# A change to a kernel

A Trainium2 kernel in Tile. Each change is traced through the code before it is run; then its result is given, and at the end why.

## The inputs

From the reference program:

~~~python
D_MODEL = 1024
BATCH = 1
SEQ = 1024
DEPTH = 2
SC_GROUPS = 8
SC_WIDTH = 512
SC_WIDTH_CONV = 3
CF_GROUPS = 8
CF_WIDTH = 512
CF_WIDTH_CONV = 31
EV_IN = 3 * SC_WIDTH + 2 * CF_WIDTH
EV_OUT_IN = SC_WIDTH + CF_WIDTH
LRU_HEADS = 8
LRU_WIDTH = 512
LRU_BLOCK = LRU_WIDTH // LRU_HEADS
LRU_CONV = 4
LRU_C = 8.0
DIL_PATTERNS = ((128, 1), (512, 4), (2048, 16))
N_DIL_GROUPS = len(DIL_PATTERNS)
DIL_HEADS = 4
DIL_HEAD_DIM = 64
DIL_OUT = DIL_HEADS * DIL_HEAD_DIM
DIL_QKV = N_DIL_GROUPS * DIL_OUT
ATTN_BLOCK = 128
OD_IN = 2 * LRU_WIDTH + 3 * DIL_QKV
OD_OUT_IN = LRU_WIDTH + DIL_OUT
D_FF = 2816
FFN_CONV = 3
N_EVEN = (DEPTH + 1) // 2
N_ODD = DEPTH // 2
EPS = 1e-6
kernel_name = "hybrid_conv_lru_dilated_trunk"
_drawn_inputs = setup_inputs
def setup_inputs(seed: int = 0) -> dict:
    key = jax.random.key(seed)
    ks = iter(jax.random.split(key, 40))
    f32 = jnp.float32
    def nrm(shape, fan_in):
        return jax.random.normal(next(ks), shape, f32) * (fan_in ** -0.5)
    def gain(shape):
        return 1.0 + 0.05 * jax.random.normal(next(ks), shape, f32)
    def bias(shape):
        return 0.01 * jax.random.normal(next(ks), shape, f32)
    u = jax.random.uniform(next(ks), (N_ODD, LRU_WIDTH), f32, minval=0.9, maxval=0.999)
    a0 = u ** (1.0 / LRU_C)
    lam = jnp.log(a0) - jnp.log1p(-a0)
    return {
        "x": jax.random.normal(next(ks), (BATCH, SEQ, D_MODEL), f32),
        "mix_norm_g": gain((DEPTH, D_MODEL)),
        "ffn_norm_g": gain((DEPTH, D_MODEL)),
        "ev_w_in": nrm((N_EVEN, D_MODEL, EV_IN), D_MODEL),
        "ev_sc_conv_w": nrm((N_EVEN, SC_WIDTH_CONV, SC_WIDTH), SC_WIDTH_CONV),
        "ev_cf_conv_w": nrm((N_EVEN, CF_WIDTH_CONV, CF_WIDTH), CF_WIDTH_CONV),
        "ev_cf_conv_b": bias((N_EVEN, CF_WIDTH)),
        "ev_cf_ln_g": gain((N_EVEN, CF_WIDTH)),
        "ev_cf_ln_b": bias((N_EVEN, CF_WIDTH)),
        "ev_w_out": nrm((N_EVEN, EV_OUT_IN, D_MODEL), EV_OUT_IN),
        "od_w_in": nrm((N_ODD, D_MODEL, OD_IN), D_MODEL),
        "od_lru_conv_w": nrm((N_ODD, LRU_CONV, LRU_WIDTH), LRU_CONV),
        "od_lru_conv_b": bias((N_ODD, LRU_WIDTH)),
        "od_lru_wa": nrm((N_ODD, LRU_HEADS, LRU_BLOCK, LRU_BLOCK), LRU_BLOCK),
        "od_lru_ba": bias((N_ODD, LRU_WIDTH)),
        "od_lru_wx": nrm((N_ODD, LRU_HEADS, LRU_BLOCK, LRU_BLOCK), LRU_BLOCK),
        "od_lru_bx": bias((N_ODD, LRU_WIDTH)),
        "od_lru_lam": lam,
        "od_q_norm_g": gain((N_ODD, DIL_HEAD_DIM)),
        "od_k_norm_g": gain((N_ODD, DIL_HEAD_DIM)),
        "od_w_out": nrm((N_ODD, OD_OUT_IN, D_MODEL), OD_OUT_IN),
        "ffn_w_gate": nrm((DEPTH, D_MODEL, D_FF), D_MODEL),
        "ffn_w_up": nrm((DEPTH, D_MODEL, D_FF), D_MODEL),
        "ffn_conv_w": nrm((DEPTH, FFN_CONV, D_FF), FFN_CONV),
        "ffn_conv_b": bias((DEPTH, D_FF)),
        "ffn_w_down": nrm((DEPTH, D_FF, D_MODEL), D_FF),
    }
def setup_inputs(seed=0):
    import zlib
    import numpy as np
    out = dict(_drawn_inputs(seed))
    spreads = {}
    factors = {'ev_cf_conv_b': 4.472,
     'ev_cf_ln_b': 8.0,
     'od_lru_conv_b': 2.811,
     'od_lru_ba': 64.0,
     'od_lru_bx': 55.104,
     'od_q_norm_g': 8.0,
     'od_k_norm_g': 8.0,
     'ffn_conv_b': 8.0}
    for name, (base, spread) in spreads.items():
        noise = np.random.default_rng([zlib.crc32(name.encode()), seed]).standard_normal(out[name].shape)
        drawn = base * np.exp(spread * noise) if base else spread * noise
        out[name] = __import__('jax').numpy.asarray(drawn.astype(out[name].dtype))
    for name, factor in factors.items():
        out[name] = (out[name] * factor).astype(out[name].dtype)
    return out
~~~

## The kernel

This version passes the check below. Parts that the changes do not touch are left out, as marked.

~~~python
import math
from contextlib import ExitStack
import numpy as np
import concourse.bass as bass
import concourse.tile as tile
from concourse import mybir
from concourse._compat import with_exitstack
F32 = mybir.dt.float32
F32R = mybir.dt.float32r
AF = mybir.ActivationFunctionType
ALU = mybir.AluOpType
AX = mybir.AxisListType
P = 128
D = 1024
S = 1024
NT = S // P
KD = D // P
EPS = 1e-6
NEG = -1.0e30
DFF = 2816
NF = DFF // P
DIL = ((128, 1), (512, 4), (2048, 16))
NH = 4
DH = 64
_C = {}
# ... lines 26 to 33 left out
NPAR = _n
U_EVIN, U_EVOUT = 0, 20
U_F = (28, 28 + 66 + 26 + 6)
U_LRU = 28 + 66
U_QKV = U_LRU + 8
U_ODOUT = U_QKV + 18
NU = U_F[1] + 66
@with_exitstack
def trunk(ctx, tc, x, wpk, par, wgate, masks, ident, out):
    nc = tc.nc
    cpool = ctx.enter_context(tc.tile_pool(name="cpool", bufs=1))
    hpool = ctx.enter_context(tc.tile_pool(name="hpool", bufs=8))
    xpool = ctx.enter_context(tc.tile_pool(name="xpool", bufs=1))
    npool = ctx.enter_context(tc.tile_pool(name="npool", bufs=1))
    wpool = ctx.enter_context(tc.tile_pool(name="wpool", bufs=4))
    rpool = ctx.enter_context(tc.tile_pool(name="rpool", bufs=2))
    dpool = ctx.enter_context(tc.tile_pool(name="dpool", bufs=1, space=bass.MemoryType.DRAM))
    uid = [0]
    def nm(s):
        uid[0] += 1
        return f"{s}_{uid[0]}"
    def h_tile():
        return hpool.tile([P, 4, 512], F32R, tag="hT", name=nm("hT"))
    def g_tile(dt=F32):
        return E["g"].tile([P, 1024], dt, tag="g", name=nm("g"))
    def x_tile(slot, a=4, b=512):
        return xpool.tile([P, a, b], F32, tag=f"x{slot}", name=nm("x"))
    class X:
        def __init__(self, at):
            self.slots = at, at + 1
            self.t = [x_tile(i) for i in self.slots]
        def c(self, c, n=1):
            a = self.t[c // 4]
            return a[:, c % 4, :] if n == 1 else a[:, c % 4:c % 4 + n, :]
    E = {}
    def e_tile(dt=F32):
        return E["e"].tile([P, 1024], dt, tag="e", name=nm("e"))
    def mm_tile():
        return E["mm"].tile([P, 1024], F32, tag="mm", name=nm("mm"))
    def tr_tile(shape):
        return E["tr"](shape)
    def open_g(st):
        E["g"] = st.enter_context(tc.tile_pool(name=nm("gp"), bufs=8, reuse_waits="tile"))
    def open_e(st):
        E["e"] = st.enter_context(tc.tile_pool(name=nm("ep"), bufs=7, reuse_waits="tile"))
        E["t"] = lambda: e_tile()[:, 0:512]
    def t_tile():
        return E["t"]()
    def open_side(st):
        for key, bufs in (("hy", 2), ("r2", 2), ("tp", 2)):
            E[key] = st.enter_context(tc.tile_pool(name=nm(key + "p"), bufs=bufs, side="right", reuse_waits="tile"))
        E["t"] = lambda: E["tp"].tile([P, 512], F32, tag="tp", name=nm("tp"))
    def open_gate(st):
        for key, bufs in (("s", 6), ("ts", 4)):
            E[key] = st.enter_context(tc.tile_pool(name=nm(key + "p"), bufs=bufs, side="left", reuse_waits="tile"))
        open_tr(st, 2)
    def open_down(st):
        E["rd"] = st.enter_context(tc.tile_pool(name=nm("rdp"), bufs=8, side="left", reuse_waits="tile"))
        E["ud"] = st.enter_context(
            tc.tile_pool(name=nm("udp"), bufs=2, space=bass.MemoryType.PSUM, reuse_waits="tile"))
        E["tr"] = lambda shape: E["ud"].tile(shape, F32, tag="ud", name=nm("ud"))
    def hy_tile():
        return E["hy"].tile([P, 4, 512], F32R, tag="hy", name=nm("hy"))
    def hw_tile():
        return wpool.tile([P, 4, 512], F32R, tag="w", name=nm("w"))
    def u_tile():
        return E["u"].tile([P, 512], F32, tag="u", name=nm("u"))
    def open_psum(st, mm_bufs, tr_bufs):
        E["mm"] = st.enter_context(
            tc.tile_pool(name=nm("mmp"), bufs=mm_bufs, space=bass.MemoryType.PSUM, reuse_waits="tile"))
        open_tr(st, tr_bufs)
    def open_tr(st, tr_bufs):
        trp = st.enter_context(
            tc.tile_pool(name=nm("trp"), bufs=tr_bufs, space=bass.MemoryType.PSUM, reuse_waits="tile"))
        E["tr"] = lambda shape: trp.tile(shape, F32, tag="tr", name=nm("tr"))
    idt = cpool.tile([P, P], F32, name="idt")
    parm = cpool.tile([P, NPAR], F32, name="parm")
    msk = cpool.tile([P, 3, P], F32, name="msk")
    one1 = cpool.tile([P, P], F32, name="one1")
    nhalf = cpool.tile([P, 8], F32, name="nhalf")
    ecst = cpool.tile([P, 4], F32, name="ecst")
# ... lines 115 to 120 left out
    def raw_tile():
        return rpool.tile([P, 1024], F32, tag="raw", name=nm("raw"))
    def fetch(u):
        raw = raw_tile()
        nc.sync.dma_start(raw, wpk[u])
        return raw
    def w_pair():
        t = hw_tile().rearrange("p (a b) c -> p a (b c)", b=2)
        return t[:, 0, :], t[:, 1, :]
    last_lo = [None]
    def split(raw, alloc, parts=(slice(0, 1024),)):
        hi, lo = w_pair() if alloc is None else (alloc(), alloc())
        for p in parts:
            nc.scalar.copy(hi[:, p], raw[:, p])
            last_lo[0] = nc.vector.tensor_sub(lo[:, p], raw[:, p], hi[:, p].bitcast(F32))
        return hi, lo
    def load_w(u, alloc=None):
        raw = raws.pop(u) if u in raws else fetch(u)
        return split(raw, alloc, cuts) if u == U_EVIN else split(raw, alloc)
    xs = [X(2 * hf) for hf in range(2)]
# ... lines 141 to 148 left out
        hf, c = i // 4, 2 * (i % 4)
# ... lines 150 to 158 left out
    def pc(name, i=0):
        c = _C[name] + i
        return parm[:, c:c + 1]
    xscr = [dpool.tile([2, P, KD, 512], F32, name=f"xscr{i}") for i in range(3)]
    fscr = [dpool.tile([NF // 2, 7, P, 512], F32, name=f"fscr{i}") for i in range(2)]
    vscr = dpool.tile([2, S, 256], F32, name="vscr")
    ascr = dpool.tile([2, S, 8], F32, name="ascr")
    oscr = dpool.tile([2, P, 1024], F32, name="oscr")
    class Pair:
        def __init__(self):
            self.t = [[h_tile() for _ in range(2)] for _ in range(2)]
        def hi(self, k):
            return self.t[0][k // 4][:, k % 4, :]
        def lo(self, k):
            return self.t[1][k // 4][:, k % 4, :]
    def mm(o, l, r, st, sp):
        nc.tensor.matmul(o, lhsT=l, rhs=r, start=st, stop=sp)
    def colvec(sm, nt, scale):
        pv = tr_tile([P, nt])
        for T in range(nt):
            mm(pv[:, T:T + 1], sm[:, T * P:(T + 1) * P], one1[:, 0:1], True, True)
        rs = cpool.tile([P, nt], F32, tag=f"rs{nt}", bufs=4, name=nm("rs"))
        nc.vector.tensor_scalar(rs, pv, scale, EPS, ALU.mult, ALU.add)
        nc.gpsimd.tensor_tensor(rs, rs, nhalf[:, :nt], ALU.pow)
        return rs
    def diag(dg, rs, nt):
        for T in range(nt):
            nc.scalar.activation(dg[:, T * P:(T + 1) * P], idt, AF.Identity, scale=rs[:, T:T + 1])
    class Norm:
        def __init__(self, n, xs):
            self.n, self.xs, self.acc, self.rs, self.dg, self.br = n, xs, {}, {}, {}, None
        def gain(self, c):
            return pc("ng", 8 * self.n + c)
        def stat(self, hf, c):
            xk = self.xs[hf].c(c)
            if hf not in self.acc:
                self.acc[hf] = npool.tile([P, 512], F32, tag="acc", name=nm("acc"))
                nc.scalar.activation(self.acc[hf], xk, AF.Square)
            else:
                sq = t_tile()
                nc.scalar.activation(sq, xk, AF.Square)
                nc.vector.tensor_add(self.acc[hf], self.acc[hf], sq)
        def prep(self, hf):
            self.rs[hf] = rs = colvec(self.acc[hf], 4, 1.0 / D)
            self.dg[hf] = t_tile()
            diag(self.dg[hf], rs, 4)
        def spread(self, hf):
            ps = tr_tile([P, 512])
            mm(ps, one1, self.dg[hf][:, 0:512], True, True)
            if self.br is None:
                self.br = npool.tile([P, 1024], F32, tag="br", name=nm("br"))
            nc.scalar.copy(self.br[:, hf * 512:(hf + 1) * 512], ps)
        def part(self, hi, lo, src, scale=None):
            if scale is None:
                nc.scalar.copy(hi, src)
                nc.vector.tensor_sub(lo, src, hi.bitcast(F32))
            else:
                nc.scalar.activation(hi, src, AF.Identity, scale=scale)
                nc.vector.scalar_tensor_tensor(lo, src, scale, hi.bitcast(F32), ALU.mult, ALU.subtract)
    class Plain(Norm):
        def __init__(self, n, xs):
            super().__init__(n, xs)
            self.hT = [Pair(), None]
        def put(self, hf, c):
            if self.hT[hf] is None:
                self.hT[hf] = Pair()
            h = self.hT[hf]
            self.part(h.hi(c), h.lo(c), self.xs[hf].c(c), self.gain(c))
    class Fast(Norm):
        def __init__(self, n, xs):
            super().__init__(n, xs)
            self.op = {}
        def tiles(self, name):
            if name not in self.op:
                a = {"T1": hy_tile, "T2": hw_tile, "T3": hw_tile}.get(name, h_tile)
                self.op[name] = (a(), a())
            return self.op[name]
        def split(self, name, k, src, scale=None):
            hi, lo = self.tiles(name)
            self.part(hi[:, k, :], lo[:, k, :], src, scale)
        def put0(self, c):
            self.split("B11" if c < 4 else "B21", c % 4, self.xs[0].c(c), self.gain(c))
        def put1(self):
            x0, x1 = self.xs[0].c, self.xs[1].c
            for k in range(4):
                t1 = x1(k)
                self.stat(1, k)
                nc.vector.tensor_sub(t1, t1, x0(k))
                nc.scalar.activation(t1, t1, AF.Identity, scale=self.gain(k))
                self.split("T1", k, t1)
            yield
            for k in range(4):
                t2 = x1(k)
                nc.vector.scalar_tensor_tensor(t2, x1(4 + k), self.gain(4 + k), t2, ALU.mult, ALU.subtract)
                self.split("T2", k, t2)
            yield
            for k in range(4):
                self.split("B22", k, x1(4 + k), self.gain(4 + k))
                self.stat(1, 4 + k)
            yield
            for k in range(4):
                t3 = x0(k)
                nc.vector.scalar_tensor_tensor(t3, t3, self.gain(k), x1(k), ALU.mult, ALU.subtract)
                self.split("T3", k, t3)
            yield
            for k in range(4):
                t4 = x0(4 + k)
                nc.vector.scalar_tensor_tensor(t4, t4, self.gain(4 + k), x1(k), ALU.mult, ALU.subtract)
                self.split("T4", k, t4)
            yield
    def in_part(ps, w, hT, hf, hook):
        wh, wl = w
        h = hT[hf]
        o = ps[:, hf * 512:(hf + 1) * 512]
        for k in range(KD):
            hook(k)
            c = slice(k * P, (k + 1) * P)
            mm(o, wh[:, c], h.hi(k), k == 0, False)
            mm(o, wl[:, c], h.hi(k), False, False)
            mm(o, wh[:, c], h.lo(k), False, k == KD - 1)
    def in_full(ps, w, hT):
        wh, wl = w
        for k in range(KD):
            c = slice(k * P, (k + 1) * P)
            for hf in range(2):
                o = ps[:, hf * 512:(hf + 1) * 512]
                mm(o, wh[:, c], hT[hf].hi(k), k == 0, False)
                mm(o, wh[:, c], hT[hf].lo(k), False, False)
            for hf in range(2):
                o = ps[:, hf * 512:(hf + 1) * 512]
                mm(o, wl[:, c], hT[hf].hi(k), False, k == KD - 1)
    def in_first(units, norm, hooks):
        pss, ws = [], []
        for hf in range(2):
            for i, u in enumerate(units):
                if hf == 0:
                    ws.append(load_w(u))
                    pss.append(mm_tile())
                in_part(pss[i], ws[i], norm.hT, hf, lambda k: hooks.get((hf, i, k), lambda: None)())
        return pss
    def in_unit(u, hT):
        w = load_w(u)
        ps = mm_tile()
        in_full(ps, w, hT)
        return ps
    def out_pair(xs, hf, cp, parts):
        ps = mm_tile()
        n = len(parts)
        t = slice(hf * 512, (hf + 1) * 512)
        for i, ((ah, al), (wh, wl)) in enumerate(parts):
            for cc in range(2):
                c = slice((2 * cp + cc) * P, (2 * cp + cc + 1) * P)
                o = ps[:, cc * 512:(cc + 1) * 512]
                mm(o, wh[:, c], ah[:, t], i == 0, False)
                mm(o, wh[:, c], al[:, t], False, False)
                mm(o, wl[:, c], ah[:, t], False, i == n - 1)
        xv = xs[hf].c(2 * cp, 2)
        nc.vector.tensor_add(xv, xv, ps.rearrange("p (a b) -> p a b", a=2))
    def conv_rest(t, src, ws, n):
        for j in range(1, n):
            nc.vector.scalar_tensor_tensor(t[:, j:], src[:, :S - j], ws(n - 1 - j), t[:, j:], ALU.mult, ALU.add)
    def rows4():
        t = [h_tile().rearrange("p (a b) c -> p a (b c)", b=2) for _ in range(2)]
        return [t[j // 2][:, j % 2, :] for j in range(4)]
    def r_tile():
        return g_tile(F32R)
    def spill(xs, n):
        def f(hf, c):
            nc.sync.dma_start(xscr[n][hf, :, c, :], xs[hf].c(c))
        return f
    def early_gate(layer, f, alloc=None):
        raw = fetch(U_F[layer] + 2 * f)
        return (raw,) + split(raw, alloc)
    class Weights:
        def __init__(self, u, early=None):
            self.made = {}
            if early is None:
                gate = fetch(u)
            else:
                gate, hi, lo = early
                for name, c in (("A11", slice(0, 512)), ("A12", slice(512, 1024))):
                    self.made[name] = (hi[:, c], lo[:, c])
            up = E["r2"].tile([P, 1024], F32, tag="r2", name=nm("r2"))
            nc.sync.dma_start(up, wpk[u + 1])
            self.s = {"A11": gate[:, 0:512], "A12": gate[:, 512:1024],
                      "A21": up[:, 0:512], "A22": up[:, 512:1024]}
        SUMS = {"S1": ("A21", "A22", ALU.add), "S2": ("S1", "A11", ALU.subtract),
                "S4": ("A12", "S2", ALU.subtract), "S3": ("A21", "A11", ALU.subtract)}
        def get(self, name):
            if name not in self.s:
                a, b, op = self.SUMS[name]
                self.s[name] = E["ts"].tile([P, 512], F32, tag="ts", name=nm("ts"))
                nc.vector.tensor_tensor(self.s[name], self.s[a], self.s[b], op)
            if name in self.made:
                return self.made.pop(name)
            w = E["s"].tile([P, 2, 512], F32R, tag="s", name=nm("s"))
            nc.scalar.copy(w[:, 0, :], self.s[name])
            nc.vector.tensor_sub(w[:, 1, :], self.s[name], w[:, 0, :].bitcast(F32))
            return w[:, 0, :], w[:, 1, :]
    def product(bank, w, b, first):
        (wh, wl), (bh, bl) = w, b
        for k in range(4):
            c = slice(k * P, (k + 1) * P)
            for j, (l, r) in enumerate(((wh[:, c], bh), (wh[:, c], bl), (wl[:, c], bh))):
                nc.tensor.matmul(bank, lhsT=l, rhs=r[:, k, :], start=first and k + j == 0,
                                 stop=k == 3 and j == 2, skip_group_check=True)
    def gate_up(layer, f, norm, w, slots):
        w, op = w or Weights(U_F[layer] + 2 * f), norm.op
        X, Y, Z = u_tile(), u_tile(), u_tile()
        lo, hi = slice(0, 512), slice(512, 1024)
        v, late = {}, []
        def evac(fn):
            late.append(fn) if f < 2 else fn()
        def flush():
            while late:
                late.pop(0)()
        def first():
            wa = x_tile(slots[0])
            v["g"], v["s5"], v["s1"] = wa[:, 0:2, :].rearrange("p a b -> p (a b)"), wa[:, 2, :], wa[:, 3, :]
            nc.scalar.copy(v["s1"], X)
        def gate():
            wb = x_tile(slots[1])
            v["t"], v["d"] = wb[:, 0:2, :].rearrange("p a b -> p (a b)"), wb[:, 2, :]
            g, t = v["g"], v["t"]
            nc.vector.tensor_mul(g, g, norm.br)
            nc.scalar.activation(t, g, AF.Identity, bias=pc(f"fb{layer}", f), scale=pc(f"fw{layer}", 44 + f))
            conv_rest(t, g, lambda i: pc(f"fw{layer}", 22 * i + f), 3)
            nc.scalar.activation(t, t, AF.Silu)
            nc.vector.tensor_mul(t, t, norm.br)
        product(X, w.get("A11"), op["B11"], True)
        evac(first)
# ... lines 390 to 393 left out
        product(Z, w.get("S1"), op["T1"], True)
        evac(lambda: nc.scalar.copy(v["s5"], Z))
        yield
        flush()
# ... lines 398 to 413 left out
        product(X, w.get("A22"), op["T4"], False)
        fs = fscr[layer][f // 2]
        nc.vector.tensor_mul(a[:, hi], t[:, hi], s5)
        if f % 2 == 0:
# ... lines 418 to 432 left out
    def down(layer, xin, make, between):
        NK = NF // 2
        steps = [(l, k) for l in range(4) for k in range(NK)]
        kp, raw, ops = {}, {}, {}
        hk = {}
        def keep(k):
            if k not in kp:
                if k < 2:
                    hk[k] = h_tile().bitcast(F32)
                    kp[k] = hk[k][:, 0:2, :]
                else:
                    q = -(k // 2)
                    if q not in hk:
                        hk[q] = h_tile().bitcast(F32)
                    kp[k] = hk[q][:, 2 * (k % 2):2 * (k % 2) + 2, :]
            return kp[k]
        def load(i):
            l, k = steps[i]
            u = U_F[layer] + 44 + 2 * k
            fs = fscr[layer][k]
            def rd():
                return E["rd"].tile([P, 2, 512], F32, tag="rd", name=nm("rd"))
            def rr():
                return rpool.tile([P, 2, 512], F32, tag="raw", name=nm("raw"))
            def acts(j):
                b = hk[i][:, 2:4, :] if i < 2 else rr() if i < 4 else rd()
                nc.sync.dma_start(b, fs[j:j + 2].rearrange("s p c -> p s c"))
                return b
            if l == 0:
                w = keep(k)
                nc.sync.dma_start(w, wpk[u:u + 2, :, 0:512].rearrange("u p c -> p u c"))
                raw[i] = (w, acts(0))
            elif l == 1:
                w = rd()
                nc.sync.dma_start(w, wpk[u:u + 2, :, 512:1024].rearrange("u p c -> p u c"))
                raw[i] = (w, acts(2))
            elif l == 2:
                w = rd()
                nc.sync.dma_start(w[:, 0, :], wpk[u, :, 512:1024])
# ... lines 472 to 477 left out
        def operands(i):
            l, k = steps[i]
            r, kt = list(raw.pop(i)), kp[k]
            if l == 1:
# ... lines 482 to 484 left out
                nc.vector.tensor_sub(kt[:, 1, :], w[:, 1, :], kt[:, 1, :])
            elif l == 2:
                nc.vector.tensor_sub(kt[:, 0, :], kt[:, 0, :], r[0][:, 0, :])
                r[0] = kt
            al = h_tile if i == 0 else hy_tile if i % 3 == 1 else hw_tile
            hi, lo = al(), al()
            for j, src in enumerate(r):
                c = slice(2 * j, 2 * j + 2)
                nc.scalar.copy(hi[:, c, :], src)
                nc.vector.tensor_sub(lo[:, c, :], src, hi[:, c, :].bitcast(F32))
            ops[i] = (hi, lo)
        LA, LO = 4, 2
# ... lines 497 to 502 left out
        yield
        xs, done = [X(2 * hf) for hf in range(2)], None
        for hf, h in ((1, 0), (0, 0), (0, 1), (1, 1)):
            for c in (4 * h, 4 * h + 2):
                nc.sync.dma_start(xs[hf].c(c, 2), xin[hf, :, c:c + 2, :])
        M = 4
        bx = [E["tr"]([P, 512]) if m < 2 else u_tile() for m in range(M)]
        bz = [u_tile() for _ in range(M)]
        def times(bank, o, w, b, first):
            hi, lo = o
            for m in range(M):
                c = slice(m * P, (m + 1) * P)
                for j, (l, r) in enumerate(((hi, hi), (hi, lo), (lo, hi))):
                    nc.tensor.matmul(bank[m], lhsT=l[:, w, c], rhs=r[:, b, :], start=first and j == 0,
                                     stop=j == 2, skip_group_check=True)
        def to_x(hf, c, bank, op=ALU.add):
            v = xs[hf].c(c)
            nc.vector.tensor_tensor(v, v, bank, op)
        operands(1)
        for i, (l, k) in enumerate(steps):
# ... lines 523 to 527 left out
            if l == 3:
                if k == 3:
                    between(done)
                times(bz, o, 0, 1, k == 0)
            else:
# ... lines 533 to 538 left out
            if l == 0:
                for m in range(M):
                    to_x(1, m, bx[m])
                for m in range(M):
                    to_x(1, m, bz[m])
            elif l == 1:
                for m in range(M):
                    to_x(0, m, bx[m])
                for m in range(M):
                    to_x(0, 4 + m, bz[m], ALU.subtract)
            elif l == 2:
                done = make(xs)
                for m in range(M):
                    to_x(0, m, bz[m], ALU.subtract)
                    done(0, m)
                for m in range(M):
                    to_x(0, 4 + m, bx[m])
                    done(0, 4 + m)
                for m in range(M):
                    to_x(1, 4 + m, bx[m])
            else:
                for m in range(M):
                    done(1, m)
                for m in range(M):
                    to_x(1, 4 + m, bz[m], ALU.subtract)
                    done(1, 4 + m)
        yield
    def ffn(layer, norm, xin, make, between, st, early):
        st2 = ExitStack()
        E["u"] = st.enter_context(
            tc.tile_pool(name=nm("up"), bufs=6, space=bass.MemoryType.PSUM, reuse_waits="tile"))
        open_gate(st2)
        w = [Weights(U_F[layer] + 2 * f, early[f]) for f in range(2)]
        more = norm.put1()
        next(more)
        next(more)
        (l0, h0), (l1, h1) = norm.xs[0].slots, norm.xs[1].slots
        slots = (h1, h0), (l0, l1)
        gen = {f: gate_up(layer, f, norm, w[f] if f < 2 else None, slots[f % 2]) for f in range(NF)}
        order = [0, 0, 1, 1, 0, 1, 0, 0, 0, 1, 0, 1, 1]
        for f in range(2, NF):
            order += [f, f - 1] + [f] * 5
        order.append(NF - 1)
        for n, f in enumerate(order):
            if n in (5, 7, 9):
                next(more)
            elif n == 8:
                norm.prep(1)
            elif n == 10:
                norm.spread(1)
            next(gen[f])
            if n == len(order) - 6:
                d = down(layer, xin, make, between)
                next(d)
            elif n == len(order) - 3:
                next(d)
        st2.close()
        st3 = ExitStack()
        open_down(st3)
        next(d)
        st3.close()
        st.close()
    def mixer0(xs, norm, hooks):
        hT = norm.hT
        us, taps, ptaps = [], [], []
        NPT = 9
        def cf_evac(j, pa, pg):
            sg, t = e_tile(), g_tile()
            nc.vector.tensor_mul(sg, norm.br, pg)
            nc.scalar.activation(sg, sg, AF.Sigmoid)
            nc.vector.tensor_mul(sg, sg, norm.br)
            nc.vector.tensor_mul(t, sg, pa)
            u = e_tile()
            nc.scalar.activation(u, t, AF.Identity, bias=pc("cfb", j), scale=pc("cfw", 4 * 30 + j))
            us.append(u)
            def dve(s):
                return lambda: nc.vector.scalar_tensor_tensor(
                    u[:, s:], t[:, :S - s], pc("cfw", 4 * (30 - s) + j), u[:, s:], ALU.mult, ALU.add)
            box = {}
            def pool(s):
                def f():
                    w = pc("cfw", 4 * (30 - s) + j)
                    if s == 1:
                        box["a"] = g_tile()
                        nc.vector.memset(box["a"][:, 0:1], 0.0)
                        nc.scalar.activation(box["a"][:, 1:], t[:, :S - 1], AF.Identity, scale=w)
                    else:
                        tmp = e_tile()
                        nc.scalar.activation(tmp[:, s:], t[:, :S - s], AF.Identity, scale=w)
                        nc.gpsimd.dma_start(box["a"][:, s:], tmp[:, s:], accum_op=ALU.add)
                return f
# ... lines 630 to 632 left out
        def run(n, m):
            for _ in range(min(m, len(ptaps))):
                ptaps.pop(0)()
            for _ in range(min(n, len(taps))):
                taps.pop(0)()
# ... lines 638 to 651 left out
        for j in range(4):
            u = U_EVIN + 8 + 3 * j
            pcv = in_unit(u, hT)
            c = e_tile()
            nc.vector.tensor_mul(c, norm.br, pcv)
            nc.vector.tensor_mul(c, c, norm.br)
            run(6, 3)
            px = in_unit(u + 1, hT)
# ... lines 660 to 662 left out
            conv_rest(t, c, lambda i: pc("scw", 4 * i + j), 3)
            nc.vector.tensor_mul(t, t, norm.br)
            run(6, 3)
            pb = in_unit(u + 2, hT)
            nc.vector.tensor_mul(t, t, pb)
            ysc.append(split(t, r_tile))
            run(6, 3)
        run(1000, 1000)
        parts = [(ysc[k], load_w(U_EVOUT + k)) for k in range(4)]
        def out_sc(i):
            out_pair(xs, i // 4, i % 4, parts)
        def colsum(on, sm):
            ps = mm_tile()
            for hf in range(2):
                s = slice(hf * 512, (hf + 1) * 512)
                mm(ps[:, s], on, sm[:, s], True, True)
            return ps
# ... lines 680 to 705 left out
        for j in range(4):
            nc.vector.tensor_mul(us[j], us[j], pr)
            nc.scalar.activation(us[j], us[j], AF.Silu, bias=pc("lnb", j), scale=pc("lng", j))
            nc.scalar.copy(vh[j], us[j])
            nc.vector.tensor_sub(vl[j], us[j], vh[j].bitcast(F32))
            ycf.append((vh[j], vl[j]))
# ... lines 712 to 714 left out
    def lru(norm):
        hT = norm.hT
        lam = parm[:, _C["lam"]:_C["lam"] + 4]
        sp = cpool.tile([P, 4], F32, name="sp")
        ab = cpool.tile([P, 4], F32, name="ab")
        z = cpool.tile([P, 4], F32, name="zz")
        z2 = cpool.tile([P, 4], F32, name="z2")
        nc.vector.scalar_tensor_tensor(ab, lam, -1.0, lam, ALU.mult, ALU.min)
        nc.gpsimd.tensor_tensor(ab, ecst, ab, ALU.pow)
        nc.vector.tensor_scalar(z, ab, 2.0, None, ALU.add)
        nc.vector.reciprocal(z, z)
        nc.vector.tensor_mul(z, z, ab)
        nc.vector.tensor_mul(z2, z, z)
        nc.vector.tensor_scalar(sp, z2, 1.0 / 17.0, 1.0 / 15.0, ALU.mult, ALU.add)
        for n in (13, 11, 9, 7, 5, 3, 1):
            nc.vector.tensor_mul(sp, sp, z2)
            nc.vector.tensor_scalar(sp, sp, 1.0 / n, None, ALU.add)
        nc.vector.tensor_mul(sp, sp, z)
        nc.vector.tensor_scalar(ab, lam, -1.0, 0.0, ALU.mult, ALU.max)
        nc.vector.scalar_tensor_tensor(sp, sp, 2.0, ab, ALU.mult, ALU.add)
        nc.vector.tensor_scalar(sp, sp, 4.0, None, ALU.mult)
        graw = raw_tile()
        nc.sync.dma_start(graw, wgate)
        gh, gl = split(graw, lambda: e_tile(F32R))
        xca, ra = ([t[:, j, :] for t in (x_tile(i, 2, 1024), x_tile(i + 1, 2, 1024)) for j in range(2)] for i in (0, 2))
        def conv(j, px):
            xc = xca[j]
            xb = e_tile()
            nc.vector.tensor_mul(xb, norm.br, px)
            nc.scalar.activation(xc, xb, AF.Identity, bias=pc("lrb", j), scale=pc("lrw", 12 + j))
            conv_rest(xc, xb, lambda i: pc("lrw", 4 * i + j), 4)
            return xc, split(xc, lambda: e_tile(F32R))
# ... lines 747 to 764 left out
        def recip(r, ix, rc):
            for q in range(4):
                s = slice(q * 256, (q + 1) * 256)
                nc.vector.tensor_scalar(rc[:, s], r[:, s], 1.0, None, ALU.add)
                nc.vector.reciprocal(rc[:, s], rc[:, s])
        def scan(r, ix, rc):
            nc.scalar.activation(r, r, AF.Sqrt)
            nc.vector.scalar_tensor_tensor(r, r, 2.0, rc, ALU.mult, ALU.mult)
            nc.gpsimd.tensor_mul(ix, ix, r)
            nc.vector.tensor_scalar(rc, rc, 2.0, -1.0, ALU.mult, ALU.add)
            nc.vector.tensor_tensor_scan(r, rc, ix, 0.0, ALU.mult, ALU.add)
            return r
# ... lines 777 to 796 left out
    def attention(ys, norm1, st):
        hT = norm1.hT
        sp_ = st.enter_context(tc.tile_pool(name="attsb", bufs=2, reuse_waits="tile"))
        pS = st.enter_context(tc.tile_pool(name="pS", bufs=2, space=bass.MemoryType.PSUM, reuse_waits="tile"))
        pT_ = st.enter_context(tc.tile_pool(name="pT", bufs=2, space=bass.MemoryType.PSUM, reuse_waits="tile"))
        pM = st.enter_context(tc.tile_pool(name="pM", bufs=2, space=bass.MemoryType.PSUM, reuse_waits="tile"))
        def small(shape, tag, bufs=4, dt=F32):
            return sp_.tile(shape, dt, tag=tag, bufs=bufs, name=nm(tag))
        def pt_tile(shape):
            return pT_.tile(shape, F32, tag="pt", name=nm("pt"))
        def project(g, which, consume):
# ... lines 808 to 810 left out
            for tt in range(4):
                ps = pM.tile([P, 2, 256], F32, tag="pm", name=nm("pq"))
                for q in range(2):
                    T = 2 * tt + q
# ... lines 815 to 831 left out
        def undefer():
            while defer:
                defer.pop(0)()
        def rstd(T):
            return norm1.rs[T // 4][:, T % 4:T % 4 + 1]
        def scaled(tt, dv, ps):
            for q in range(2):
                nc.scalar.activation(dv[:, q, :], ps[:, q, :], AF.Identity, scale=rstd(2 * tt + q))
# ... lines 840 to 856 left out
                def turn():
                    qf = qn.rearrange("p a b -> p (a b)")
                    tp = pt_tile([P, 2, 2, P])
                    for pr in range(2):
                        for q in range(2):
                            nc.tensor.transpose(
                                tp[:, pr, q, :], qf[:, q * 256 + pr * P:q * 256 + (pr + 1) * P], idt)
                    for pr in range(2):
                        src = tp[:, pr].rearrange("p q t -> p (q t)").rearrange("p (i r) -> p r i", r=d)
                        n = 256 // d
                        dv = dst[pr].rearrange("p (r i) -> p r i", r=d)[:, :, tt * n:(tt + 1) * n]
                        nc.scalar.activation(dv, src, AF.Identity, scale=gcol)
# ... lines 869 to 872 left out
            def consume(tt, ps):
                if g == 0:
                    dv = dst[tt // 2].rearrange("p (b c) -> p b c", c=256)[:, 2 * (tt % 2):2 * (tt % 2) + 2, :]
                    scaled(tt, dv, ps)
                else:
                    vs = small([P, 2, 256], "k2", 3)
                    scaled(tt, vs, ps)
                    nc.sync.dma_start(
                        vscr[g - 1, tt * 256:(tt + 1) * 256, :].rearrange("(q p) c -> p q c", p=P), vs)
# ... lines 882 to 895 left out
        def qkv(g, box):
            box["v"] = [g_tile(), g_tile()]
            box["k"], box["q"] = ([t[:, 0, :], t[:, 1, :]] for t in (x_tile(g % 2 * 2, 2, 1024), x_tile(g % 2 * 2 + 1, 2, 1024)))
            yield from v_proj(g, box["v"])
            yield from qk_proj(g, 1, box["k"])
            yield from qk_proj(g, 0, box["q"])
        def blocks(g):
            d = DIL[g][1]
            L = S // d
            if g == 2:
                return [(m * P, 1) for m in range(8)]
            return [(r * L + b * P, 2 if b else 1) for r in range(d) for b in range(L // P)]
        def attend(g, box, bi, consume):
# ... lines 909 to 911 left out
            def scores():
                sc = t["sc"] = pS.tile([P, 2, 2, 256], F32, tag="S", name=nm("S"))
# ... lines 914 to 937 left out
            def turn():
                sm = t["sm"]
                pT = t["pT"] = small([P, 2, 4, P], "pT", 2)
                for kk in range(nk):
                    tp = pt_tile([P, 4, P])
                    for h in range(NH):
                        nc.tensor.transpose(tp[:, h, :], sm[:, h, kk * P:(kk + 1) * P], idt)
                    if kk == 0:
                        nc.scalar.copy(pT[:, kk], tp)
                    else:
                        nc.vector.tensor_copy(pT[:, kk], tp)
            def values():
                o = t["sc"][:, 0]
                pT = t["pT"]
                for pr in range(2):
                    for kk in range(nk):
                        vb = bi - (nk - 1) + kk
                        for hh in range(2):
                            c = (vb % 4) * 256 + (2 * pr + hh) * DH
                            mm(o[hh * 64:(hh + 1) * 64, pr, 0:P], vs[vb // 4][:, c:c + DH], pT[:, kk, 2 * pr + hh, :],
                               kk == 0, kk == nk - 1)
                return consume(bi, t["res"], o[:, :, 0:P], pT)
            return scores, turn, values
        qgs = cpool.tile([P, 1], F32, name="qgs")
        nc.vector.tensor_scalar(qgs, pc("qg"), DH ** -0.5, None, ALU.mult)
        def keep_att(g):
            d = DIL[g][1]
            ot = [npool.tile([P, 2, 512], F32, tag="br", name=nm("ot")), small([P, 2, 512], "ot", 1)]
# ... lines 966 to 980 left out
        def run(gen, n=1):
            for _ in range(n):
                if next(gen, 0) == 0:
                    return False
            return True
# ... lines 986 to 1010 left out
        xs = {}
        def reload(hf, after):
            xs[hf] = X(2 - 2 * hf)
            for i, t in enumerate(xs[hf].t):
                nc.vector.tensor_copy(t[:, 0:4:2, 0:1].rearrange("p a b -> p (a b)"), after[:, 2 * i:2 * i + 2])
            for c in range(0, KD, 2):
                nc.sync.dma_start(xs[hf].c(c, 2), xscr[1][hf, :, c:c + 2, :])
        yh, yl = rows4(), rows4()
        for j in range(4):
            nc.scalar.copy(yh[j], ys[j])
            nc.vector.tensor_sub(yl[j], ys[j], yh[j].bitcast(F32))
        reload(0, last)
# ... lines 1023 to 1026 left out
        R = {}
        def fetch_R(T):
            R[T] = small([P, 2, 8], "R", 3)
            nc.sync.dma_start(R[T], ascr[:, T * P:(T + 1) * P, :].rearrange("g p c -> p g c"))
        at = {}
        def combine(bi, res, o, pT):
            rg = R[bi]
            oc = small([P, 2, P], "oc", 2)
            nc.scalar.copy(oc, o)
            M = small([P, 4], "M")
            nc.vector.tensor_max(M, rg[:, 0, 0:4], rg[:, 1, 0:4])
# ... lines 1038 to 1048 left out
            wf = pT.rearrange("p a b c -> p (a b c)")[:, 0:768]
            nc.scalar.copy(wf.rearrange("p (g d) -> p g d", d=DH),
                           e.rearrange("p g h -> p (g h)").unsqueeze(2).broadcast_to([P, 12, DH]))
            if bi % 4 == 0:
                at[bi // 4] = [r_tile().rearrange("p (a b) -> p a b", a=2) for _ in range(2)]
            ah, al = at[bi // 4]
            def turn():
# ... lines 1056 to 1064 left out
                nc.vector.tensor_add(vs[0], vs[0], oc)
                nc.scalar.copy(ah[:, :, t], vs[0])
                nc.vector.tensor_sub(al[:, :, t], vs[0], ah[:, :, t].bitcast(F32))
            return turn
        def lru_part(ps, hf, c, last):
            t = slice(hf * 512, (hf + 1) * 512)
            cs = slice(c * P, (c + 1) * P)
            for i, ((ah, al), (wh, wl)) in enumerate(plru):
                mm(ps, wh[:, cs], ah[:, t], i == 0, False)
                mm(ps, wh[:, cs], al[:, t], False, False)
                mm(ps, wl[:, cs], ah[:, t], False, last and i == 3)
        def att_part(ps, hf, c, first):
            cs = slice(c * P, (c + 1) * P)
            ah, al = at[hf]
            for i, (wh, wl) in enumerate(patt):
                mm(ps, wh[:, cs], ah[:, i, :], first and i == 0, False)
                mm(ps, wh[:, cs], al[:, i, :], False, False)
                mm(ps, wl[:, cs], ah[:, i, :], False, i == 1)
        def to_x(hf, c, ps):
            nc.vector.tensor_add(xs[hf].c(c), xs[hf].c(c), ps)
        def bank(name):
            return pM.tile([P, 512], F32, tag="pm", name=nm(name))
        def out_lru(hf, c):
            ps = bank("pl")
            lru_part(ps, hf, c, True)
            to_x(hf, c, ps)
        def out_att(hf, c):
            ps = bank("pa")
            att_part(ps, hf, c, True)
            to_x(hf, c, ps)
        norm = Fast(3, xs)
        keep = spill(xs, 2)
        E["tr"] = pt_tile
        E["t"] = lambda: small([P, 512], "k2", 3)
# ... lines 1099 to 1108 left out
        for n in range(10):
# ... lines 1110 to 1112 left out
            if n == 3:
                patt = [load_w(U_ODOUT + 4 + k, r_tile) for k in range(2)]
            if n == 8:
                reload(1, nmx[7])
# ... lines 1117 to 1125 left out
            if n >= 6:
                for _, _, c in f:
                    keep(0, c)
                    norm.stat(0, c)
                    norm.put0(c)
            if n >= 1:
                tn[n - 1] = att[n - 1][2]()
            if n >= 2:
                tn[n - 2]()
        norm.prep(0)
        two = [pS.tile([P, 2, 512], F32, tag="S", name=nm("po")) for _ in range(2)]
        banks = [two[0][:, 0, :], two[0][:, 1, :], bank("po"), bank("po"), two[1][:, 0, :], two[1][:, 1, :]]
        for c in range(6):
            lru_part(banks[c], 1, c, False)
            if c == 1:
                tn[7]()
            elif c == 2:
                norm.spread(0)
                early = [early_gate(1, f) for f in range(2)]
        for c in range(KD):
            if c < 6:
# ... lines 1147 to 1151 left out
            to_x(1, c, ps)
            keep(1, c)
        return norm, early
    norm = Plain(0, xs)
    for hf in range(2):
        for c in range(KD):
            norm.put(hf, c)
    for c in range(KD):
        norm.stat(0, c)
    def second():
        norm.spread(0)
        for c in range(KD):
            norm.stat(1, c)
    parts = mixer0(xs, norm, {(0, 2, 4): lambda: norm.prep(0), (1, 0, 0): second,
                              (1, 1, 4): lambda: norm.prep(1), (1, 2, 2): lambda: norm.spread(1)})
    ste.close()
    st = ExitStack()
    open_side(st)
    norm2 = Fast(2, xs)
    keep = spill(xs, 0)
    for hf in range(2):
        for cp in range(4):
            out_pair(xs, hf, cp, parts)
            if (hf, cp) == (0, 1):
                early = [early_gate(0, f, r_tile) for f in range(2)]
            elif (hf, cp) == (1, 1):
                norm2.prep(0)
            elif (hf, cp) == (1, 2):
                norm2.spread(0)
            for c in (2 * cp, 2 * cp + 1):
                keep(hf, c)
                if hf == 0:
                    norm2.stat(0, c)
                    norm2.put0(c)
    stp.close()
    stw.close()
    box = {}
    def to_mixer1(xs):
        n, keep = Plain(1, xs), spill(xs, 1)
        box["n"] = n
        def f(hf, c):
            keep(hf, c)
            n.stat(hf, c)
            n.put(hf, c)
        return f
    def between0(done):
        box["n"].prep(0)
        box["n"].spread(0)
    ffn(0, norm2, xscr[0], to_mixer1, between0, st, early)
    norm = box["n"]
    stw, ste = ExitStack(), ExitStack()
    open_g(stw)
    open_e(ste)
    open_psum(ste, 3, 2)
    ys = lru(norm)
    ste.close()
    st = ExitStack()
    norm, early = attention(ys, norm, st)
    st.close()
    stw.close()
    def to_out(xs):
        return lambda hf, c: nc.sync.dma_start(out[hf, :, c, :], xs[hf].c(c))
    st = ExitStack()
    open_side(st)
    ffn(1, norm, xscr[2], to_out, lambda done: None, st, early)
def _stationary(w):
    k, n = w.shape
    return w.reshape(k // P, P, n // P, P).transpose(2, 1, 0, 3).reshape(n // P, P, k)
def _moving(w):
    return w.reshape(w.shape[0] // P, P, w.shape[1])
def _chan(v):
    v = v.reshape(-1, v.shape[-1] // P, P)
    return v.transpose(2, 0, 1).reshape(P, -1)
def _pack(a):
# ... lines 1226 to 1231 left out
    units += list(_moving(a["ev_w_out"][0]))
    def ffn(l):
        g, u = _stationary(a["ffn_w_gate"][l]), _stationary(a["ffn_w_up"][l])
        r = []
        for f in range(NF):
            r += [g[f], u[f]]
        return r + list(_moving(a["ffn_w_down"][l]))
    units += ffn(0)
    w = a["od_w_in"][0]
    units += list(_stationary(w[:, :1024]))
# ... lines 1242 to 1246 left out
    units += list(_moving(a["od_w_out"][0]))
    units += ffn(1)
    wpk = np.stack(units)
    par = np.concatenate(
        [_chan(a["mix_norm_g"]), _chan(a["ffn_norm_g"]), _chan(a["ev_sc_conv_w"][0]), _chan(a["ev_cf_conv_w"][0]), _chan(a["ev_cf_conv_b"]),
         _chan(a["ev_cf_ln_g"]), _chan(a["ev_cf_ln_b"]), _chan(a["od_lru_conv_w"][0]),
         _chan(a["od_lru_conv_b"]), _chan(a["od_lru_ba"]), _chan(a["od_lru_bx"]), _chan(a["od_lru_lam"]),
         np.tile(a["od_q_norm_g"][0], 2)[:, None], np.tile(a["od_k_norm_g"][0], 2)[:, None],
# ... lines 1255 to 1261 left out
    wg = wg.reshape(P, 1024)
    q = np.arange(P)[:, None]
    k = np.arange(P)[None, :]
    m = np.zeros((P, 3, P), np.float32)
    m[:, 0] = np.where(k >= q, 0.0, NEG)
# ... lines 1267 to 1271 left out
def kernel(**inputs):
# ... lines 1273 to 1277 left out
    for name, a in packed.items():
        a = np.ascontiguousarray(a)
        arrays[f"in_{name}_dram"] = a
        args.append(nc.dram_tensor(f"in_{name}_dram", a.shape, F32, kind="ExternalInput").ap())
    args.append(nc.dram_tensor("out_0_dram", (2, P, KD, 512), F32, kind="ExternalOutput").ap())
# ... lines 1283 to 1287 left out
~~~

## The check

Each version is built for the chip and then run in the instruction-level simulator with its race detector on. The run must end, and the outputs must be finite and agree with the reference within bounds. A version can fail by a data race, a semaphore race, a deadlock, NaN or inf, wrong values, a read of memory that it has not written, or a refusal by the build. The simulator fills memory that was never written with NaN and refuses most reads of bytes that still belong to an earlier tile. Tile gives a tile its slot at its first write; tiles of one tag take their slots in the order in which the code first writes them, while other ready work may be reordered; a deadlock over slots is found when the kernel is built.

## Change 1, to the kernel above

~~~diff
--- before.py
+++ after.py
@@ -563,14 +563,15 @@
                     to_x(1, 4 + m, bz[m], ALU.subtract)
                     done(1, 4 + m)
         yield
-    def ffn(layer, norm, xin, make, between, st, early):
+    def ffn(layer, norm, xin, make, between, st, early, more=None):
         st2 = ExitStack()
         E["u"] = st.enter_context(
             tc.tile_pool(name=nm("up"), bufs=6, space=bass.MemoryType.PSUM, reuse_waits="tile"))
         open_gate(st2)
         w = [Weights(U_F[layer] + 2 * f, early[f]) for f in range(2)]
-        more = norm.put1()
-        next(more)
+        if more is None:
+            more = norm.put1()
+            next(more)
         next(more)
         (l0, h0), (l1, h1) = norm.xs[0].slots, norm.xs[1].slots
         slots = (h1, h0), (l0, l1)
@@ -1169,20 +1170,21 @@
     open_side(st)
     norm2 = Fast(2, xs)
     keep = spill(xs, 0)
-    for hf in range(2):
-        for cp in range(4):
-            out_pair(xs, hf, cp, parts)
-            if (hf, cp) == (0, 1):
-                early = [early_gate(0, f, r_tile) for f in range(2)]
-            elif (hf, cp) == (1, 1):
-                norm2.prep(0)
-            elif (hf, cp) == (1, 2):
-                norm2.spread(0)
-            for c in (2 * cp, 2 * cp + 1):
-                keep(hf, c)
-                if hf == 0:
-                    norm2.stat(0, c)
-                    norm2.put0(c)
+    more = norm2.put1()
+    for hf, cp in ((0, 0), (0, 1), (1, 0), (1, 1), (0, 2), (0, 3), (1, 2), (1, 3)):
+        out_pair(xs, hf, cp, parts)
+        if (hf, cp) == (0, 1):
+            early = [early_gate(0, f, r_tile) for f in range(2)]
+        for c in (2 * cp, 2 * cp + 1):
+            keep(hf, c)
+            if hf == 0:
+                norm2.stat(0, c)
+                norm2.put0(c)
+        if (hf, cp) == (0, 2):
+            next(more)
+        elif (hf, cp) == (1, 2):
+            norm2.prep(0)
+    norm2.spread(0)
     stp.close()
     stw.close()
     box = {}
@@ -1197,7 +1199,7 @@
     def between0(done):
         box["n"].prep(0)
         box["n"].spread(0)
-    ffn(0, norm2, xscr[0], to_mixer1, between0, st, early)
+    ffn(0, norm2, xscr[0], to_mixer1, between0, st, early, more)
     norm = box["n"]
     stw, ste = ExitStack(), ExitStack()
     open_g(stw)
~~~

### Trace

1. The diff, hunk by hunk.
 - `ffn` gains `more=None`. `put1()` and its first `next` now run only when nothing is passed. The buffers behind that stage are tags `hy`, `tp`, `acc` and the `x` slots.
 - The loop after `open_side(st)` becomes the list `(0,0),(0,1),(1,0),(1,1),(0,2),(0,3),(1,2),(1,3)`. It touches PSUM tag `mm`, the x tiles, `xscr[0]`, and tags `hT`, `acc`, `tp`, `w`, `hy`, `raw` and `g`.
 - `next(more)` moves to after `(0,2)`, `prep(0)` to after `(1,2)`, and `spread(0)` to after the loop. They touch `acc`, `tp`, `hy`, `tr`, `rs4`, `br` and the x tiles.
 - The call for layer 0 passes `more`; the call for layer 1 is unchanged.

2. The `ffn` change. With `more` passed, one stage has already run, and the one remaining `next(more)` runs stage 2 (T2). The `next` calls at n = 5, 7 and 9 then run stages 3, 4 and 5. That is five yields in total, as before. For layer 1, `more is None`, so both early `next` calls run. The stage count matches on both paths.

3. Does stage 1 at `(0,2)` find its operands? It reads `x1(k)` and `x0(k)` for k = 0..3. `out_pair` with (hf, cp) writes chunks 2cp and 2cp+1, so (1,0) and (1,1) finish `x1(0..3)`, and (0,0) and (0,1) finish `x0(0..3)`. All four calls come earlier in the list. Values are present.

4. Does overwriting `x1(k)` with the difference spoil the spill? `keep(1, k)` for k = 0..3 is emitted in trips (1,0) and (1,1), before stage 1 emits `nc.vector.tensor_sub(t1, t1, x0(k))`. Tile tracks the write after the DMA's read and orders it. Later `out_pair` calls for hf = 1 touch only chunks 4 to 7. Closed by `for c in (2 * cp, 2 * cp + 1): keep(hf, c)`.

5. Which tiles does stage 1 take? `split("T1", ...)` takes `hy_tile` twice, filling tag `hy` (bufs 2), which `open_side` opened just above. No earlier `hy` tile exists in this pool, so it gets its slots. Tag `hT` (bufs 8) has B11's two tiles from (0,0) and B21's two from (0,2), the same four as before. No extra demand arises there.

6. Now `self.stat(1, k)` inside stage 1. For k = 0, `hf not in self.acc` holds for hf = 1, so it runs `self.acc[hf] = npool.tile([P, 512], F32, tag="acc", ...)` and writes it with a Square. `npool` has `bufs=1`, and this call does not override it. There is one `acc` slot.

7. Who holds that slot? `norm2.acc[0]` was first written by `stat(0,0)` in trip (0,0). Before the change, its last reader was `prep(0)` in trip (1,1), emitted before the first `stat(1,·)` in `ffn`. After the change, when `next(more)` runs after (0,2), only `stat(0,0..5)` have been emitted. Still to come in program order are `stat(0,6)` and `stat(0,7)` in trip (0,3), and `prep(0)` after (1,2). `prep(0)` calls `colvec(self.acc[hf], 4, 1.0 / D)`, four matmuls that read `acc[0]`. All of these use the same tile object, since `self.acc[0]` is kept in the dictionary.

8. So `acc[1]`'s first write must wait for the release of `acc[0]`, and that release depends on all its accessors, the later ones included. Can the scheduler get out by running the later accessors first, as other ready work? That has to be tested against what they need.

9. `stat(0,6)` runs `sq = t_tile()`, then a Square into `sq`, then `nc.vector.tensor_add(self.acc[hf], self.acc[hf], sq)`. At this point `E["t"]` is the one `open_side` set, tag `tp` with bufs 2. Tiles of one tag are first written in the order of the code. The `tp` sequence around the place is:
 - `stat(0,1)` to `stat(0,5)`: five tiles, each released once its add to `acc[0]` has run;
 - `stat(1,1)`, `stat(1,2)`, `stat(1,3)`: three tiles from stage 1;
 - `stat(0,6)`, `stat(0,7)`: two tiles;
 - the `dg` tile of `prep(0)`.

10. Run by hand. The first five `sq` tiles pass through the two slots. `stat(1,0)`'s Square wants the `acc` slot and is held. `stat(1,1)`'s Square into `sq` needs only x1(1) and takes one `tp` slot; its reader `tensor_add(acc[1], acc[1], sq)` is held behind the Square of `stat(1,0)`. `stat(1,2)`'s Square takes the other slot and its add is held likewise. `stat(1,3)` now has no slot. `stat(0,6)` stands behind `stat(1,3)` in the tag, so its Square cannot be first written, and its add into `acc[0]` cannot run.

11. The cycle: `acc[1]` needs `acc[0]` released; the release needs the adds of `stat(0,6)` and `stat(0,7)`; these need a `tp` slot after the tile of `stat(1,3)`; that tile needs a `tp` slot freed by the add of `stat(1,1)`; that add needs `acc[1]`. Could more slots open? Tag `tp` has two buffers in `open_side`, and nothing else frees one. Reordering does not help, because every link is a data dependency, the first-write order of a tag, or a wait for a slot that is still held.

12. Does any other instance of the accumulator interfere? `norm`'s (Plain 0) two `acc` tiles were read by `norm.prep(0)` and `norm.prep(1)` inside `mixer0`'s hooks, so they are released before. They neither cause nor cure the cycle.

13. `spread(0)` after the loop: it reads `dg[0]` made by `prep(0)` after (1,2) and takes `tr_tile`, before `stp.close()`. It writes `br[:, 0:512]` of a new `br` tile. It is emitted after `prep(0)`, so its source is named and written. The `early_gate` call still falls after (0,1), unchanged in its tags. The omitted parts of `mixer0` do not bear on the `acc` or `tp` order here.

14. Weighing. Spill order, stage count and operand presence hold up. The single fault is that `acc[1]` is first written while `acc[0]` still has two adds and four matmul reads to come, with one `acc` slot and two `tp` slots. It is certain on every schedule and concerns slots alone, so the build should find the cycle and stop before any value is compared. The forecast is a deadlock over slots.

Verdict before the run: it deadlocks (chance of passing: 3 in 100).

### Result

The version deadlocked.

~~~text
DeadlockException: Deadlock detected!
Tile r2_293_2591 (needed by I-2592, InstDMACopy from kernel.py::342) is waiting for a slot of tag 'r2' of pool 'r2p_205' (bufs=2); all of that tag's slots are held by r2_248_2271, r2_249_2273.
Tile acc_228_2116 (needed by I-2117, InstActivation from kernel.py::196) is waiting for a slot of tag 'acc' of pool 'npool' (bufs=1); all of that tag's slots are held by acc_208_1958.
Tile tp_233_2138 (needed by I-2139, InstActivation from kernel.py::199) is waiting for a slot of tag 'tp' of pool 'tpp_206' (bufs=2); all of that tag's slots are held by tp_231_2124, tp_232_2131.
Tile x_268_2399 (needed by I-2400, InstTensorCopy from kernel.py::378) is waiting for a slot of tag 'x3' of pool 'xpool' (bufs=1); all of that tag's slots are held by x_8_96.
Tile x_282_2498 (needed by I-2499, InstTensorCopy from kernel.py::378) is waiting for a slot of tag 'x0' of pool 'xpool' (bufs=1); all of that tag's slots are held by x_5_93.
Tile s_287_2530 (needed by I-2531, InstTensorCopy from kernel.py::355) is waiting for a slot of tag 's' of pool 'sp_245' (bufs=6); all of that tag's slots are held by s_259_2345, s_267_2384, s_270_2405, s_274_2437, s_279_2468, s_284_2504.
Tile raw_329_2880 (needed by I-2881, InstDMACopy from kernel.py::125) is waiting for a slot of tag 'raw' of pool 'rpool' (bufs=2); all of that tag's slots are held by raw_292_2589, raw_311_2738.
If the tiles on a line above must be live at the same time, raise bufs= for their tag or give some of them another tag.
  line 1285, in kernel: with tile.TileContext(nc, schedule_with_timeline_sim=True) as tc:
~~~

## Trying a fix

Steps 7 to 11 found it: acc_228 is acc[1], held out by acc_208, which is acc[0]; tp_231 and tp_232 fill tag tp and tp_233 waits. The repair must emit prep(0) before stage 1; reordering suffices, and needs no second acc buffer.

~~~diff
--- before.py
+++ after.py
@@ -1181,8 +1181,7 @@
                 norm2.stat(0, c)
                 norm2.put0(c)
-        if (hf, cp) == (0, 2):
+        if (hf, cp) == (0, 3):
+            norm2.prep(0)
             next(more)
-        elif (hf, cp) == (1, 2):
-            norm2.prep(0)
     norm2.spread(0)
     stp.close()
~~~

After (0,3) all eight stats of half 0 are emitted, and prep(0) reads acc[0] before stage 1 asks for the slot. The dg tile holds one tp slot until spread(0); the other serves stat(1,1) to stat(1,3) in turn, because their adds can now run. Stage 1 still runs inside the loop, before (1,2). No space is added. The remaining risk is a second cycle between the early hy tiles and left-out lines, which looks small. Chance of passing: 90 in 100.

The patched version passed the check.

The run confirms that the patched order has no cycle over slots and passes the check; it was not run on a chip. The patch cures the fault: stage 1 follows the last accesses to `acc[0]` in program order. It gives up one trip of the head start, `(0, 3)` instead of `(0, 2)`. "The repair must emit prep(0) before stage 1" is too strong: a second `acc` buffer would also open the cycle, its space untested.

## Why change 1 failed

The deciding rule comes from the check's description: Tile gives a tile its slot at its first write, and tiles of one tag are first written in code order. Other ready work may be reordered, but not past that order. The `r2`, `x3`, `x0`, `s` and `raw` lines of the message are likely downstream waits.

Before the change, `norm2.prep(0)` at `(1, 1)` came ahead of every `stat(1, ...)`.

On a chip. The build stops while the instructions are being ordered, so no program exists and nothing reaches a chip.

The trace in hindsight. Steps 6 to 11 decided it and hold. Recounts hold: five yields in `put1`, sums of chunks 0 to 5 emitted before stage 1, four matmuls in `colvec` for `prep(0)`. The first result settles step 8's question whether the scheduler could run the later accessors first: it could not. Step 13's `tr_tile` rests on a pool whose opening is left out, and the patched version keeps `spread(0)` where the change put it and passes. The runs showed no second fault.

To carry over. When part of a stage moves ahead of another tile's last access, check whether its new tile must wait for that tile's slot because their tag has no other free, and whether its scratch tiles, held until the new tile is written, fill a common tag ahead of those that the remaining accesses need.
